# A change to a kernel

A Trainium2 kernel in raw Bass. Each change is traced through the code before it is run; then its result is given, and at the end why.

## The inputs

From the reference program:

~~~python
D_MODEL = 1024
BATCH = 1
SEQ = 256
DEPTH = 2
DEC_BATCH = 8
DEC_SEQ = 4
PAST_LEN = 1024
PAGE_SIZE = 128
N_HEADS = 16
N_KV_HEADS = 4
HEAD_DIM = D_MODEL // N_HEADS
Q_PER_KV = N_HEADS // N_KV_HEADS
IDX_HEADS = 16
IDX_DIM = 64
TOPK_MAX = 256
Q_BLOCK = 128
ATTN_SCALE = HEAD_DIM ** -0.5
INDEX_SCALE = (IDX_HEADS ** -0.5) * (IDX_DIM ** -0.5)
Q_COLS = N_HEADS * HEAD_DIM
KV_COLS = N_KV_HEADS * HEAD_DIM
QI_COLS = IDX_HEADS * IDX_DIM
IN_SPLITS = (Q_COLS, KV_COLS, KV_COLS, QI_COLS, IDX_DIM, IDX_HEADS)
IN_COLS = Q_COLS + 2 * KV_COLS + QI_COLS + IDX_DIM + IDX_HEADS
SSM_GROUP = 16
SSM_GROUPS = D_MODEL // SSM_GROUP
SSM_STATE = 64
DT_MIN = 0.001
DT_MAX = 0.1
D_FF = 2816
N_EXPERTS = 8
TOP_K_EXPERTS = 2
D_FF_EXPERT = 2816
N_ATTN_LAYERS = (DEPTH + 1) // 2
N_SSM_LAYERS = DEPTH // 2
RMS_EPS = 1e-6
kernel_name = "dsa_s5_hybrid_decode_step"
~~~

The reference program's inputs, by name, type and shape:

~~~text
x_prompt: float32 [1, 256, 1024]
x_sample: float32 [8, 4, 1024]
cache_k: float32 [1, 80, 128, 4, 64]
cache_v: float32 [1, 80, 128, 4, 64]
cache_kidx: float32 [1, 80, 128, 64]
state_s5_re: float32 [1, 8, 64, 64]
state_s5_im: float32 [1, 8, 64, 64]
page_table: int32 [8, 8]
attn_norm_g: float32 [1, 1024]
attn_w_in: float32 [1, 1024, 2640]
attn_g_q: float32 [1, 64]
attn_g_k: float32 [1, 64]
attn_g_kidx: float32 [1, 64]
attn_w_o: float32 [1, 1024, 1024]
dense_norm_g: float32 [1, 1024]
dense_w_gate: float32 [1, 1024, 2816]
dense_w_up: float32 [1, 1024, 2816]
dense_w_down: float32 [1, 2816, 1024]
s5_norm_g: float32 [1, 1024]
s5_w_in: float32 [1, 1024, 1024]
s5_a_re: float32 [1, 64, 64]
s5_a_im: float32 [1, 64, 64]
s5_log_dt: float32 [1, 64]
s5_b_re: float32 [1, 64, 64, 16]
s5_b_im: float32 [1, 64, 64, 16]
s5_c_re: float32 [1, 64, 16, 64]
s5_c_im: float32 [1, 64, 16, 64]
s5_d: float32 [1, 1024]
s5_w_glu: float32 [1, 1024, 2048]
moe_norm_g: float32 [1, 1024]
moe_w_router: float32 [1, 1024, 8]
moe_b_router: float32 [1, 8]
moe_w_gate: float32 [1, 8, 1024, 2816]
moe_w_up: float32 [1, 8, 1024, 2816]
moe_w_down: float32 [1, 8, 2816, 1024]
~~~

## The kernel

This version passes the check below. Parts that the changes do not touch are left out, as marked.

~~~python
import math
import numpy as np
import concourse.bass as bass
from concourse import mybir
P = 128
F32, F32R, BF16, I32 = mybir.dt.float32, mybir.dt.float32r, mybir.dt.bfloat16, mybir.dt.int32
ALU, ACT, AX = mybir.AluOpType, mybir.ActivationFunctionType, mybir.AxisListType
D, KD = 1024, 8
TP, NB, TS = 256, 8, 4
NS = NB * TS
T = TP + NS
BLK = [(0, 128), (128, 128), (256, NS)]
NPG, PG = 8, 128
PAST = NPG * PG
NKEY = PAST + NS
POOL = 80
H, G, HD = 16, 4, 64
TOPK_P, TOPK_S = 64, 256
IDX_SCALE = (16 ** -0.5) * (64 ** -0.5)
ATT_SCALE = HD ** -0.5
FF, NF = 2816, 22
NE = 8
SJ = 32
L = 128
EPS = 1e-6
NEG, GONE = -1.0e30, -3.0e38
CAP = 128
ROUNDS = 3
CH, UNIT, RING = 1024, 3072, 6
U_IN, U_WO, U_GU, U_DN, U_S5 = 0, 7, 10, 25, 33
# ... lines 31 to 36 stand in the diff
SLOT_USES = [len(range(s, NF, MSLOTS)) for s in range(MSLOTS)]
Y_BANKS = (0, 1, 2, 3, 4, 7)
def layout(parts):
    at, n = {}, 0
    for name, size in parts:
        at[name] = (n, size)
        n += size
    return at, n
CONST, NCONST = layout([("ident", 128), ("ones", 128), ("pair", 128), ("iota", 128), ("before", 128),
                        ("nc01", 512), ("wsel", 128), ("nmask", 32)])
CONSTB, NCONSTB = layout([("negid", 128), ("rows", 512)])
PARAM, NPARAM = layout([("g0", 8), ("g1", 8), ("g2", 8), ("g3", 8), ("gq", 1), ("dskip", 8), ("gk", 64),
                        ("gki", 64), ("br", 8), ("are", 32), ("aim", 32), ("ldt", 32), ("wr", 64)])
S5P, NS5P = layout([("bre", 512), ("bim", 512), ("s0", 512)])
A_CONST = 0
A_CONSTB = A_CONST + NCONST
A_PARAM = A_CONSTB + NCONSTB // 2
A_X = A_PARAM + NPARAM
A_XN = A_X + KD * T
# ... lines 56 to 62 stand in the diff
B_Q = B_KI + T
B_QB = B_Q + KD * T
B_KT = B_QB + NB * 64
B_KN = B_KT + 2 * T
B_VN = B_KN + 768
B_KIN = B_VN + 768
B_ST = B_KIN + 432
B_KV = B_ST + 128
B_PB = B_KV + 8192
N_PB = 4448
B_SC = B_PB + N_PB
B_SEL = B_SC + NKEY
B_SCP = B_SEL + NKEY // 2
B_SELP = B_SCP + 512
B_END = B_SELP + 256
D_H = A_PH
# ... lines 79 to 85 stand in the diff
S_S5P = S_XS + 2 * SJ * 32
S_END = S_S5P + NS5P
S_U = A_PH
S_AB = S_U + KD * T
S_G = S_AB + 1024
S_GS = S_G + 512
S_PO = S_GS + 512
# ... lines 93 to 95 left out
M_XN = A_PH
M_RT = M_XN + 3 * D
N_RT = 640
M_S = M_RT + N_RT
M_SG = M_S + 3 * CAP
M_ST = M_SG + 3 * CAP
M_SI = M_ST + T
M_H = M_SI + 2 * CAP
# ... lines 104 to 110 stand in the diff
def build(nc, dr):
    up = lambda n: (n + 31) // 32 * 32
    arena_at = up(nc.sbuf_base)
    arena = nc.alloc_sbuf_tensor("arena", [P, A_END], F32)
    ring_at = up(nc.sbuf_base)
# ... lines 116 to 121 stand in the diff
    counts = nc.alloc_sbuf_tensor("counts", [1, 1], I32)
    ps = nc.alloc_psum_tensor("ps", [P, 8, 512], F32)
    def v(off, *dims):
        n = math.prod(dims)
        a = arena[:, off:off + n]
        if len(dims) == 1:
            return a
        names = "abcdef"[:len(dims)]
        return a.rearrange(f"p ({' '.join(names)}) -> p {' '.join(names)}", **dict(zip(names, dims)))
# ... lines 131 to 137 left out
    def const(name):
# ... lines 139 to 146 left out
    ident, ones, pairsum, iota, before = (const(x) for x in ("ident", "ones", "pair", "iota", "before"))
# ... lines 148 to 153 left out
    x, xn, rstd = v(A_X, KD, T), v(A_XN, KD, T), v(A_RS, T)
    qi, qib = v(B_QI, KD, TP), v(B_QIB, NB, 2, 8, TS)
    kit, q, qb = v(B_KI, T), v(B_Q, KD, T), v(B_QB, NB, 2, 2, G, TS)
    kt = v(B_KT, 2, T)
    kn, vn, kin = v(B_KN, 3, 256), v(B_VN, 3, 256), v(B_KIN, 3, 144)
    st = v(B_ST, 128)
    kidx = v(B_KV, NB, PAST)
# ... lines 161 to 165 left out
    sc = v(B_SC, NKEY)
    sel = vb(B_SEL, NKEY)
    scp = v(B_SCP, 2, TP)
    selp = vb(B_SELP, 2, TP)
    hT, sg = v(D_H, NF, T), v(D_SG, 2, T)
    cs = v(D_CS, 2, SJ, L)
    ct = v(S_CT, 3, SJ, 32)
    bt = v(S_BT, 2, KD, 128)
    xs = v(S_XS, 2, SJ, NS)
# ... lines 175 to 179 left out
    xnat = v(M_XN, 3, D)
# ... lines 181 to 185 left out
    xg_hi, xg_lo, ht_hi, ht_lo = (part(x, k) for x, k in (("xg_hi", KD), ("xg_lo", KD), ("ht_hi", 2), ("ht_lo", 2)))
    wg_hi, wd_hi = part("wg_hi", 2), part("wd_hi", 2)
# ... lines 188 to 191 left out
    def sp_(i, n=1):
        return v(A_SP + SJ * i, n * SJ)
    (DT, LR, LI, MAG, KK, RED, SINT, COST, ABR, ABI, DEN, FR, FI, T1, T2, T3, T4, T5) = range(18)
    PWR, CARRY, LASTG, FIN, EPSC = 18, 20, 22, 24, 26
    def ringc(n, part):
        return ring[:, n % RING, part * CH:(part + 1) * CH].rearrange("p (k m) -> p k m", k=KD)
    def past_keys(b):
        if b // 2 in (0, 3):
            return v(B_KV + (b % 2) * 4096, 2, PAST)
        return ring[:, KV_SLOTS[b // 2][2 * (b % 2)], 0:2 * PAST].rearrange("p (a k) -> p a k", a=2)
    def past_values(b, j):
        if b // 2 in (0, 3):
            return v(B_KV + (b % 2) * 4096 + 2048 + j * 256, 256)
        slots = KV_SLOTS[b // 2]
# ... lines 206 to 220 stand in the diff
    def moe_slot_lo(s):
        return ring_lo[:, s, :] if s < RING else more_lo[:, s - RING, :]
    block = nc.Block()
    block.__enter__()
    def page(eng, b, j):
        i = b * NPG + j
        return eng.value_load(pages[0:1, i:i + 1], min_val=0, max_val=POOL - 1)
    def kv_place_free(eng, bp):
        if bp == 0:
            eng.wait_ge(S["idx"], 4)
        elif bp == 1:
# ... lines 232 to 244 stand in the diff
            sp.dma_start(ring[:, n % RING, :], dr["wpre"][n]).then_inc(S[f"ld{n % RING}"], 16)
        for n in range(U_WO):
            load_unit(n)
        for b in range(NB):
            if b % 2 == 0:
                kv_place_free(sp, b // 2)
            for j in range(NPG):
                r = page(sp, b, j)
                sp.dma_start(past_keys(b)[:, :, j * PG:(j + 1) * PG],
                             dr["ck"][bass.ds(r, 1)].rearrange("a p c k -> p (a c) k")
                             ).then_inc(S[f"k_in{b // 2}"], 16)
        sp.wait_ge(S["so_mm"], 3)
        for n in range(U_WO, U_WO + 6):
            load_unit(n)
        sp.wait_ge(S["so_mm"], 4)
        sp.dma_start(v(S_S5P, NS5P), dr["s5p"]).then_inc(S["s5p"], 16)
        for n in range(U_WO + 6, U_PRE):
            if n == U_S5 + 1:
                sp.wait_ge(S["tab"], 1)
                sp.dma_start(v(S_CT, 2, SJ, 32), dr["s5c"]).then_inc(S["s5c"], 16)
# ... lines 265 to 290 left out
        for i, (t0, nt) in enumerate(BLK):
            sp.wait_ge(S["fin_c"], 2 * (i + 1))
            sp.dma_start(dr["y"][t0:t0 + nt, :], v(M_XN, 3, D)[0:nt, i, :]).then_inc(S["out"], 16)
        sp.wait_ge(S["out"], 16 * 3)
        sp.wait_ge(S["act"], 16 * ACT_STORES)
    @block.tensor
    def _(pe):
        mm = nc.tensor.matmul
        def unit_in(n):
            pe.wait_ge(S[f"ld{n % RING}"], 16 * (n // RING + 1))
        def norm_sums(i):
            pe.wait_ge(S["sq"], i + 1)
            for k in range(KD):
                m = mm(ps[:, 7, 0:T], ones, xn[:, k, :], start=(k == 0), stop=(k == KD - 1))
            m.then_inc(S["ss"], 1)
        def project(out, chunk, i=None):
            for k in range(KD):
                if i is not None:
# ... lines 309 to 315 stand in the diff
                unit_in(c // 3)
            if c >= 4:
                pe.wait_ge(S["qi_ev"], c - 3)
            m = project(ps[:, c % 4, 0:T], ringc(c // 3, c % 3), 0 if c == 0 else None)
            m.then_inc(S["qi_mm"], 1)
            if c % 3 == 2:
                pe.wait_ge(S["qi_mm"], c + 1)
                pe.sem_inc(S["unit"], 1)
        for i, (t0, nt) in enumerate(BLK):
# ... lines 325 to 327 left out
            m.then_inc(S["ki_mm"], 1)
        pe.wait_ge(S["ki_mm"], 3)
        pe.sem_inc(S["unit"], 1)
        def q_chunk(c):
            n, part = U_IN + (CQ + c) // 3, (CQ + c) % 3
            unit_in(n)
            if c < 4:
                pe.wait_ge(S["qi_ev"], 4 + c + 1)
# ... lines 336 to 340 left out
                pe.sem_inc(S["unit"], 1)
# ... lines 342 to 345 left out
            nc.tensor.transpose(ps[:, 4, t0:t0 + nt], kin[0:nt, i, 0:128], ident[0:nt, 0:nt]).then_inc(S["ki_tr"], 1)
# ... lines 347 to 367 left out
        for part, (c0, nn) in enumerate(((0, 512), (512, 512), (1024, NS))):
# ... lines 369 to 386 left out
        pe.sem_inc(S["unit"], 2)
        for hf in range(2):
# ... lines 389 to 478 left out
        def s_values(bp):
            pe.wait_ge(S["sl_n"], bp + 1)
            pr = prob[bp % 2]
            for gi, blocks in enumerate(((0, 1, 2, 3), (4, 5, 6, 7), (8,))):
# ... lines 483 to 491 left out
                m.then_inc(S["st_mm"], 1)
            pe.wait_ge(S["st_c"], 3 * bp + 3)
            pe.wait_ge(S[f"v_in{bp}"], 16 * 2 * NPG)
            pt = probt[bp % 2]
            for b2 in range(2):
                for p in range(2):
                    col = 64 * b2 + 32 * p
                    o = ps[:, 3 * (bp % 2) + 2, 128 + col:128 + col + 32]
                    for j in range(9):
                        nk = 128 if j < 8 else NS
                        w = past_values(2 * bp + b2, j)[:, p * 128:(p + 1) * 128] if j < 8 else vn[0:NS, 2, p * 128:(p + 1) * 128]
                        m = mm(o, w, pt[0:nk, j, col:col + 32], start=(j == 0), stop=(j == 8))
            m.then_inc(S["so_mm"], 1)
        for bp in (0, 2):
            s_logits(bp)
            s_logits(bp + 1)
            s_values(bp)
            s_values(bp + 1)
        pe.wait_ge(S["so"], 4)
# ... lines 511 to 520 stand in the diff
        norm_sums(1)
        for f in range(NF):
# ... lines 523 to 532 stand in the diff
                    pe.sem_inc(S["unit"], 1)
        for mch in range(8):
            n = U_DN + mch
            unit_in(n)
            if mch >= 2:
                pe.wait_ge(S["dn"], mch - 1)
            w = ring[:, n % RING, 0:NF * 128].rearrange("p (k m) -> p k m", k=NF)
            for f in range(NF):
                if mch == 0:
                    pe.wait_ge(S["h"], f + 1)
                m = mm(ps[:, 6 + mch % 2, 0:T], w[:, f, :], hT[:, f, :], start=(f == 0), stop=(f == NF - 1))
            m.then_inc(S["dn_mm"], 1)
            pe.wait_ge(S["dn_mm"], mch + 1)
            pe.sem_inc(S["unit"], 1)
# ... lines 547 to 556 stand in the diff
                pe.sem_inc(S["unit"], 1)
        pe.wait_ge(S["bd"], 1)
        for part in range(2):
            if part:
                pe.wait_ge(S["bd"], 2)
            for mch in range(8):
                m = nc.tensor.transpose(ps[:, 2 * part + mch // 4, (mch % 4) * 128:(mch % 4) * 128 + 128],
                                        nbd[:, 4 * mch:4 * mch + 4].rearrange("p a b c -> p (a b c)"), ident)
            m.then_inc(S["bt_mm"], 1)
        pe.wait_ge(S["u"], 8)
        pe.wait_ge(S["bt"], 2)
        pe.wait_ge(S["ctn"], 1)
        def s_in(i):
# ... lines 570 to 572 left out
            if i >= 4:
                pe.wait_ge(S["pin"], i - 3)
            if i >= SJ + 4:
                pe.wait_ge(S["xs"], i - SJ - 3)
# ... lines 577 to 580 left out
        def s_out(i):
# ... lines 582 to 591 left out
            mm(o, ct[:, 1, j, :], pb[:, 0, :], start=False, stop=True).then_inc(S["y_mm"], 1)
# ... lines 593 to 597 left out
        pe.wait_ge(S["hs"], 1)
        for mch in range(8):
            for qd in range(4):
                j = 4 * mch + qd
                o = ps[32 * qd:32 * qd + 32, 6, mch * NS:(mch + 1) * NS]
                mm(o, ct[:, 0, j, :], xs[:, 0, j, :], start=True, stop=False)
                m = mm(o, ct[:, 1, j, :], xs[:, 1, j, :], start=False, stop=True)
        m.then_inc(S["ys_mm"], 1)
        pe.wait_ge(S["z"], 16)
        pe.wait_ge(S["zs"], 1)
        for mch in range(8):
            if mch >= 2:
                pe.wait_ge(S["glu"], mch - 1)
# ... lines 611 to 618 stand in the diff
        norm_sums(3)
        pe.wait_ge(S["xn"], 32)
        for i, (t0, nt) in enumerate(BLK):
            for k in range(KD):
                m = mm(ps[0:nt, 6, i * 8:i * 8 + 8], xn[:, k, t0:t0 + nt], wr[:, k, :], start=(k == 0), stop=(k == KD - 1))
        m.then_inc(S["rl_mm"], 1)
        for i, (t0, nt) in enumerate(BLK):
            for hf in range(2):
                b = 2 * i + hf
                if b == 0:
                    pe.wait_ge(S["glu"], 8)
                for k in range(4):
                    m = nc.tensor.transpose(ps[0:nt, b, k * 128:(k + 1) * 128], xn[:, 4 * hf + k, t0:t0 + nt], ident)
                m.then_inc(S["xt_mm"], 1)
        pe.wait_ge(S["route"], 1)
# ... lines 634 to 640 left out
        m.then_inc(S["pos_mm"], 1)
        def gather(n):
            pe.wait_ge(S["mS"], n + 1)
            for k in range(KD):
# ... lines 645 to 647 left out
                if k % 4 == 3:
                    m.then_inc(S["mg_mm"], 1)
        def expert(n):
            pe.wait_ge(S["xg_lo"], n * 2 + 2)
            def gate_up(j):
                if j == 2:
                    pe.wait_ge(S["macc"], n * 8 + 5)
                if j > 2:
                    pe.wait_ge(S["mh"], n * NF + (j - 2))
# ... lines 657 to 663 stand in the diff
                    mm(o, xg_hi[:, k, :], lo[:, c], start=False, stop=False)
                    m = mm(o, xg_lo[:, k, :], wg_hi[:, j % 2, c], start=False, stop=(k == KD - 1))
                m.then_inc(S["mgu"], 1)
            def turn(j):
                pe.wait_ge(S["mh"], n * NF + (j + 1))
                if j >= 2:
                    pe.wait_ge(S["ht_lo"], n * NF + (j - 1))
                nc.tensor.transpose(ps[:, 5 + j % 2, 0:CAP], he[:, j % 2, :], ident).then_inc(S["ht_mm"], 1)
            def down(j):
                pe.wait_ge(S["ht_lo"], n * NF + (j + 1))
                pe.wait_ge(S["wd_lo"], n * NF + (j + 1))
                if j == 0:
                    pe.wait_ge(S["macc"], n * 8 + 7)
                lo = moe_slot_lo(j % MSLOTS)[:, 2 * CH:3 * CH]
# ... lines 678 to 683 left out
                m.then_inc(S["unit"], 1)
# ... lines 685 to 707 left out
        pe.wait_ge(S["cnt"], 1)
# ... lines 709 to 712 left out
        pe.wait_ge(S["moe_end"], 1)
        for i, (t0, nt) in enumerate(BLK):
            for hf in range(2):
# ... lines 716 to 718 left out
                m.then_inc(S["fin_mm"], 1)
    @block.scalar
    def _(act):
        a = nc.scalar.activation
        cp = nc.scalar.copy
        eps = sp_(EPSC)[:, 0:1]
        def norm(i):
            a(xn.rearrange("p a b -> p (a b)"), x.rearrange("p a b -> p (a b)"), ACT.Square).then_inc(S["sq"], 1)
            act.wait_ge(S["ss"], i + 1)
# ... lines 728 to 735 stand in the diff
        act.wait_ge(S["s5a"], 1)
        a(sp_(MAG), sp_(LR), ACT.Exp).then_inc(S["s5b"], 1)
        act.wait_ge(S["s5a"], 2)
        a(sp_(SINT), sp_(RED), ACT.Sin)
        a(sp_(COST), sp_(T1), ACT.Sin).then_inc(S["s5b"], 1)
        act.wait_ge(S["z_bd"], 1)
        for c in range(8):
            act.wait_ge(S["qi_mm"], c + 1)
            b = ps[:, c % 4, :]
            cp(qi[:, c, :], b[:, 0:TP])
# ... lines 746 to 748 left out
            m.then_inc(S["qi_ev"], 1)
        for i, (t0, nt) in enumerate(BLK):
            act.wait_ge(S["ki_mm"], i + 1)
            if i:
                act.wait_ge(S["ki_ev"], i)
            cp(kin[0:nt, i, 0:64], ps[0:nt, 4 + i, 0:64])
            a(kin[0:nt, i, 128:144], ps[0:nt, 4 + i, 64:80], ACT.Copy, scale=IDX_SCALE)
            a(st[0:nt, 16:80], ps[0:nt, 4 + i, 0:64], ACT.Square, accum_out=st[0:nt, i:i + 1]).then_inc(S["ki_ev"], 1)
# ... lines 757 to 779 left out
        for hf in range(2):
# ... lines 781 to 808 left out
        def p_exp(i):
# ... lines 810 to 817 left out
            for g in range(G):
                m = a(v(B_PB + (i % 2) * 1024, G, 256)[:, g, 0:nk],
                      ps[:, 2 * (i % 2) + g // 2, (g % 2) * 256:(g % 2) * 256 + nk], ACT.Exp,
                      bias=stt[:, 4 + g:5 + g], scale=ATT_SCALE, accum_out=stt[:, 8 + g:9 + g])
# ... lines 822 to 833 left out
        def s_exp(bp):
            act.wait_ge(S["sl_mx"], bp + 1)
            if bp == 0:
                act.wait_ge(S["po_mm"], 8)
            if bp >= 2:
                act.wait_ge(S["st_mm"], 3 * (bp - 1))
            b = ps[:, 3 * (bp % 2):3 * (bp % 2) + 3, :].rearrange("p a b -> p (a b)")
            stt = st[:, 64 + 16 * (bp % 2):80 + 16 * (bp % 2)]
            a(prob[bp % 2], b[:, 0:NKEY], ACT.Exp, bias=stt[:, 1:2], scale=ATT_SCALE, accum_out=stt[:, 2:3]
              ).then_inc(S["sl_e"], 1)
        def s_turn(bp):
            for gi in range(3):
                k = 3 * bp + gi
                act.wait_ge(S["st_mm"], k + 1)
                if gi == 0 and bp >= 2:
                    act.wait_ge(S["so_mm"], bp - 1)
                pt = probt[bp % 2].rearrange("p a b -> p (a b)")
                if gi < 2:
                    cp(pt[:, gi * 512:gi * 512 + 512], ps[:, 6 + k % 2, :]).then_inc(S["st_c"], 1)
                else:
                    cp(pt[0:NS, 1024:1152], ps[0:NS, 6 + k % 2, 0:128]).then_inc(S["st_c"], 1)
        for bp in (0, 2):
            s_exp(bp)
# ... lines 857 to 874 stand in the diff
            cp(bt[:, part].rearrange("p a b -> p (a b)"),
               ps[:, 2 * part:2 * part + 2, :].rearrange("p a b -> p (a b)")).then_inc(S["bt"], 1)
        for i in range(2 * SJ + 8):
            if SJ <= i < 2 * SJ:
                act.wait_ge(S["pin"], i + 1)
                cp(xs[:, :, i - SJ, :], ps[:, i % 4, 0:2 * (L + NS)].rearrange("p (a t) -> p a t", a=2)[:, :, L:L + NS]
                   ).then_inc(S["xs"], 1)
            k = i - 2
            if 0 <= k < 2 * SJ:
                act.wait_ge(S["gs"], k + 1)
                if k == SJ:
                    act.wait_ge(S["carry"], 1)
                gv = v(S_GS + (k % 2) * 256, 2, L)
                cp(v(A_SP + SJ * LASTG, 2, SJ)[:, :, k % SJ], gv[:, :, L - 1]).then_inc(S["last"], 1)
            zi = i // 4 - 2
            if i % 4 == 3 and 0 <= zi < 16:
                act.wait_ge(S["zin"], zi + 1)
                bk, mch = zi // 8, zi % 8
# ... lines 893 to 899 stand in the diff
            a(v(S_G, 2, T)[:, mch % 2, :], ps[:, 2 + mch % 2, 0:T], ACT.Sigmoid).then_inc(S["gsg"], 1)
        act.dma_start(dr["s5p_out"], v(A_SP + SJ * FIN, 2 * SJ)).then_inc(S["act"], 16)
        for part in range(2):
            act.dma_start(dr["s5s_out"][part], v(S_PO, 2, SJ, NB)[:, part]).then_inc(S["act"], 16)
        act.wait_ge(S["glu"], 8)
        norm(3)
        for b in range(6):
            i, hf = b // 2, b % 2
            nt = BLK[i][1]
            act.wait_ge(S["xt_mm"], b + 1)
            m = cp(xnat[0:nt, i, hf * 512:(hf + 1) * 512], ps[0:nt, b, :])
        m.then_inc(S["xnat"], 1)
        act.wait_ge(S["rexp"], 1)
        lg = v(M_RT, 3, 8)
        for i in range(3):
            m = a(v(M_RT + 48, 3, 8)[:, i, :], lg[:, i, :], ACT.Exp, bias=v(M_RT + 72, 3, 8)[:, i, 0:1])
        m.then_inc(S["rexp"], 1)
        def gathered(n):
            for hf in range(2):
                act.wait_ge(S["mg_mm"], n * 2 + (hf + 1))
                cp(xg_hi[:, 4 * hf:4 * hf + 4, :].rearrange("p a b -> p (a b)"), ps[:, 5 + hf, :]
                   ).then_inc(S["xg_hi"], 1)
        def gate_up_high(n, j):
# ... lines 923 to 929 stand in the diff
            for j in range(NF + 1):
                if j < NF:
                    act.wait_ge(S["mgu"], n * NF + (j + 1))
                    if j > 1:
                        act.wait_ge(S["mh"], n * NF + (j - 1))
                    a(sil[:, j % 2, :], ps[:, j % 3, 0:CAP], ACT.Silu).then_inc(S["msil"], 1)
                if j >= 1:
                    act.wait_ge(S["ht_mm"], n * NF + j)
                    if j >= 3:
                        act.wait_ge(S["unit"], n * NF + (U_PRE + j - 2))
                    cp(ht_hi[:, (j - 1) % 2, :], ps[:, 5 + (j - 1) % 2, 0:CAP]).then_inc(S["ht_hi"], 1)
                if j + 2 < NF:
                    gate_up_high(n, j + 2)
                if j < NF:
                    if j >= 2:
                        act.wait_ge(S["unit"], n * NF + (U_PRE + j - 1))
                    cp(wd_hi[:, j % 2, :], moe_slot(j % MSLOTS)[:, 2 * CH:3 * CH]).then_inc(S["wd_hi"], 1)
                if j == 5:
                    act.wait_ge(S["mSt"], n + 1)
                    cp(gatedT, ps[:, 7, 0:T]).then_inc(S["mStc"], 1)
# ... lines 950 to 958 left out
        for b in range(6):
            i, hf = b // 2, b % 2
            nt = BLK[i][1]
            act.wait_ge(S["fin_mm"], b + 1)
            cp(xnat[0:nt, i, hf * 512:(hf + 1) * 512], ps[0:nt, Y_BANKS[b], :]).then_inc(S["fin_c"], 1)
    @block.vector
    def _(dve):
        V = nc.vector
        chained = [0]
        def link(ins):
            chained[0] += 1
            ins.then_inc(S["dve"], 1)
            dve.wait_ge(S["dve"], chained[0])
        V.memset(sp_(EPSC)[:, 0:1], EPS).then_inc(S["bias"], 1)
        link(V.memset(v(B_KN, B_KV - B_KN), 0.0))
        def norm(i):
            dve.wait_ge(S["rt"], i + 1)
            link(V.reciprocal(rstd, rstd))
# ... lines 977 to 983 stand in the diff
        def ts(o, a_, s1, op0, s2=None, op1=None):
            if op1 is None:
                link(V.tensor_scalar(sp_(o), sp_(a_), s1, None, op0))
            else:
                link(V.tensor_scalar(sp_(o), sp_(a_), s1, s2, op0, op1))
        def reduce_angle(o, src):
            big = 1.5 * 2.0 ** 23
            ts(T2, src, 1.0 / (2 * math.pi), ALU.mult, big, ALU.add)
            ts(T2, T2, big, ALU.subtract)
# ... lines 993 to 999 left out
        dve.wait_ge(S["s5b"], 1)
        link(V.tensor_tensor(sp_(LR), param("are"), sp_(DT), ALU.mult))
        V.tensor_tensor(sp_(LI), param("aim"), sp_(DT), ALU.mult).then_inc(S["s5a"], 1)
        dve.wait_ge(S["s5a"], 1)
# ... lines 1004 to 1006 left out
        dve.sem_inc(S["s5a"], 1)
# ... lines 1008 to 1033 left out
        for b2 in range(2):
            for r in range(2):
                dst = st[0:NS, :].rearrange("p (b r c t) -> p b r c t", b=2, r=2, c=8)[:, b2, r]
# ... lines 1037 to 1057 left out
        for hf in range(2):
# ... lines 1059 to 1064 left out
            dve.sem_inc(S["q_n"], 1)
# ... lines 1066 to 1106 left out
            V.tensor_scalar(stt[:, 4:8], stt[:, 0:4], ATT_SCALE, None, ALU.mult).then_inc(S["pl_mx"], 1)
# ... lines 1108 to 1129 left out
        V.tensor_scalar(sel[0:NS, :], sc[0:NS, :], -2.0e38, None, ALU.is_gt).then_inc(S["sel"], 1)
        def s_max(bp):
            stt = st[:, 64 + 16 * (bp % 2):80 + 16 * (bp % 2)]
            b = ps[:, 3 * (bp % 2):3 * (bp % 2) + 3, :].rearrange("p a b -> p (a b)")
            dve.wait_ge(S["sl_mm"], bp + 1)
            link(V.tensor_reduce(stt[:, 0:1], b[:, 0:NKEY], AX.X, ALU.max, negate=True))
            V.tensor_scalar(stt[:, 1:2], stt[:, 0:1], ATT_SCALE, None, ALU.mult).then_inc(S["sl_mx"], 1)
            dve.wait_ge(S["sl_e"], bp + 1)
            link(V.reciprocal(stt[:, 3:4], stt[:, 2:3]))
            V.tensor_scalar(prob[bp % 2], prob[bp % 2], stt[:, 3:4], None, ALU.mult).then_inc(S["sl_n"], 1)
        def s_done(bp):
            dve.wait_ge(S["so_mm"], bp + 1)
            for r in range(2):
                o = slice(64 * r, 64 * r + 64)
                for b2 in range(2):
                    t0 = TP + (2 * bp + b2) * TS
                    src = ps[o, 3 * (bp % 2) + 2, 128 + 64 * b2:192 + 64 * b2].rearrange(
                        "q (p r g t) -> q p r g t", p=2, r=2, g=G)[:, :, r]
                    dst = xn[o, :, t0:t0 + TS].rearrange("q (p g) t -> q p g t", p=2)
                    m = V.tensor_copy(dst, src)
            m.then_inc(S["so"], 1)
        for bp in (0, 2):
            s_max(bp)
# ... lines 1153 to 1187 stand in the diff
        frb = sp_(FR).unsqueeze(2).broadcast_to([P, SJ, 16])
        fib = sp_(FI).unsqueeze(2).broadcast_to([P, SJ, 16])
        for part in range(2):
            V.tensor_tensor(t1, nbim if part else nbre, frb, ALU.mult)
            link(V.tensor_tensor(t2, nbre if part else nbim, fib, ALU.mult))
            if part:
                dve.wait_ge(S["bt_mm"], 1)
            for g2 in range(2):
                o = slice(64 * g2, 64 * g2 + 64)
                link(V.tensor_tensor(nbd[o, :, g2, :], t1[o], t2[o], ALU.add if part else ALU.subtract))
            dve.sem_inc(S["bd"], 1)
        dve.wait_ge(S["s5c"], 16)
        link(V.tensor_scalar(ct[:, 2], ct[:, 0], -1.0, None, ALU.mult))
        V.tensor_scalar(ct[:, 1], ct[:, 1], -1.0, None, ALU.mult).then_inc(S["ctn"], 1)
        link(V.memset(v(A_SP + SJ * CARRY, 2 * SJ), 0.0))
        carry = v(A_SP + SJ * CARRY, 2, SJ)
# ... lines 1204 to 1221 left out
        def sum_in(i):
            ab, gin = v(S_AB + (i % 2) * 512, 2, 2, L), v(S_G + (i % 2) * 256, 2, L)
# ... lines 1224 to 1227 left out
            V.tensor_tensor(gin[:, 1], ab[:, 0, 1], ab[:, 1, 0], ALU.subtract).then_inc(S["gin"], 1)
        def scan(i):
            j = i % SJ
            gin, gs = v(S_G + (i % 2) * 256, 2, L), v(S_GS + (i % 2) * 256, 2, L)
# ... lines 1232 to 1237 left out
            V.tensor_tensor_scan(gs[:, 1], mg, gin[:, 1], carry[:, 1, j:j + 1], ALU.mult, ALU.add).then_inc(S["gs"], 1)
# ... lines 1239 to 1266 left out
        dve.wait_ge(S["gs"], 2 * SJ)
        for t in range(TS):
            hr, hi = (s0[:, 0], s0[:, 1]) if t == 0 else (xv[:, 0, :, :, t - 1], xv[:, 1, :, :, t - 1])
            for part in range(2):
                V.tensor_tensor(ta, hi if part else hr, abr, ALU.mult)
                link(V.tensor_tensor(tb, hr if part else hi, abi, ALU.mult))
                link(V.tensor_tensor(ta, ta, tb, ALU.add if part else ALU.subtract))
                link(V.tensor_tensor(xv[:, part, :, :, t], xv[:, part, :, :, t], ta, ALU.add))
        dve.sem_inc(S["hs"], 1)
        for zi in range(14, 16):
            z_in(zi)
        dve.wait_ge(S["y_mm"], 64)
        dve.wait_ge(S["po_out"], 64)
        link(V.tensor_copy(v(S_PO, 2, SJ, NB), xv[:, :, :, :, TS - 1]))
        dve.wait_ge(S["ys_mm"], 1)
        dve.wait_ge(S["z"], 16)
# ... lines 1283 to 1289 stand in the diff
            V.tensor_tensor(x[:, mch, :], x[:, mch, :], sgm, ALU.add).then_inc(S["glu"], 1)
        norm(3)
        R = lambda k: v(M_RT + 24 * k, 3, 8)
        lg, selm, ex, mx, gt, eq, comb, pos = (R(k) for k in range(8))
        link(V.memset(v(M_RT, N_RT), 0.0))
        dve.wait_ge(S["rl_mm"], 1)
        for i, (t0, nt) in enumerate(BLK):
            link(V.tensor_tensor(lg[0:nt, i, :], ps[0:nt, 6, i * 8:i * 8 + 8], param("br")[0:nt, :], ALU.add))
# ... lines 1298 to 1308 left out
        V.tensor_tensor(selm, gt, eq, ALU.add).then_inc(S["route"], 1)
        dve.wait_ge(S["route"], 1)
        link(V.tensor_scalar(mx, mx, -1.0, None, ALU.mult))
        dve.sem_inc(S["rexp"], 1)
# ... lines 1313 to 1326 left out
        V.tensor_copy(counts[0:1, 0:1], v(M_RT + 216, 1)[0:1, :]).then_inc(S["cnt"], 1)
        dve.wait_ge(S["cnt"], 1)
        dve.wait_ge(S["act"], 16 * ACT_STORES)
        dve.wait_ge(S["xnat"], 1)
        posr, selr, comr = (v(M_RT + o, 80) for o in (240, 320, 400))
        def select(n):
# ... lines 1333 to 1337 left out
                                    comr[0:nt, bass.ds(c, 1)], ALU.is_equal, ALU.mult)
            m.then_inc(S["mS"], 1)
        def gathered(n):
            for hf in range(2):
                dve.wait_ge(S["xg_hi"], n * 2 + (hf + 1))
                k = slice(4 * hf, 4 * hf + 4)
                V.tensor_tensor(xg_lo[:, k, :], ps[:, 5 + hf, :].rearrange("p (a b) -> p a b", a=4), xg_hi[:, k, :],
# ... lines 1345 to 1354 stand in the diff
            for j in range(NF + 1):
                if j < NF:
                    dve.wait_ge(S["msil"], n * NF + (j + 1))
                    if j >= 2:
                        dve.wait_ge(S["ht_mm"], n * NF + (j - 1))
                    V.tensor_tensor(he[:, j % 2, :], sil[:, j % 2, :], ps[:, j % 3, CAP:2 * CAP], ALU.mult
                                    ).then_inc(S["mh"], 1)
                if j >= 1:
                    dve.wait_ge(S["ht_hi"], n * NF + j)
                    if j >= 3:
                        dve.wait_ge(S["unit"], n * NF + (U_PRE + j - 2))
                    V.tensor_tensor(ht_lo[:, (j - 1) % 2, :], ps[:, 5 + (j - 1) % 2, 0:CAP], ht_hi[:, (j - 1) % 2, :],
                                    ALU.subtract).then_inc(S["ht_lo"], 1)
                if j + 2 < NF:
                    gate_up_low(n, j + 2)
                if j == 6:
                    dve.wait_ge(S["mSt"], n + 1)
                    select(n + 1)
            dve.wait_ge(S["unit"], n * NF + (U_PRE + NF))
            V.tensor_copy(yn, ps[:, 3:5, :].rearrange("p a b -> p (a b)")
                          ).then_inc(S["my"], 1)
            gathered(n + 1)
            for k in range(KD):
                dve.wait_ge(S["msc_mm"], n * KD + (k + 1))
                V.tensor_tensor(x[:, k, :], x[:, k, :], ps[:, SCATTER_BANKS[k % 4], 0:T], ALU.add
                                ).then_inc(S["macc"], 1)
        dve.sem_inc(S["macc"], KD)
# ... lines 1382 to 1385 left out
        more = dve.value_load(counts[0:1, 0:1], min_val=0, max_val=T)
        with dve.If(more > CAP):
            with dve.Fori(NE, ROUNDS * NE) as n:
                expert(n)
        V.memset(v(M_RT, 1), 0.0).then_inc(S["moe_end"], 1)
    @block.gpsimd
    def _(pool):
# ... lines 1393 to 1399 stand in the diff
                pool.dma_start(kidx[:, b, j * PG:(j + 1) * PG],
                               dr["cki"][bass.ds(r, 1)].rearrange("a p k -> p (a k)")).then_inc(S["kidx"], 16)
        for b in range(NB):
            if b % 2 == 0:
                kv_place_free(pool, b // 2)
            for j in range(NPG):
# ... lines 1406 to 1411 stand in the diff
            if i >= 2:
                pool.wait_ge(S["y_mm"], i - 1)
            gs = v(S_GS + (i % 2) * 256, 2, L)
            g.tensor_tensor(v(S_PO + (i % 2) * 512, 2, 2, L), gs.unsqueeze(1).broadcast_to([P, 2, 2, L]),
                            cs[:, :, j].unsqueeze(2).broadcast_to([P, 2, 2, L]), ALU.mult).then_inc(S["po_out"], 1)
        def expert(n):
            for j in range(NF):
                pool.wait_ge(S["wd_hi"], n * NF + (j + 1))
                c = slice(2 * CH, 3 * CH)
                g.tensor_tensor(moe_slot_lo(j % MSLOTS)[:, c], moe_slot(j % MSLOTS)[:, c], wd_hi[:, j % 2, :],
                                ALU.subtract).then_inc(S["wd_lo"], 1)
        with pool.Fori(0, NE) as n:
            expert(n)
        pool.wait_ge(S["cnt"], 1)
# ... lines 1426 to 1454 left out
def lay_out(i):
# ... lines 1456 to 1472 left out
    wo = f["attn_w_o"][0][np.concatenate(order)]
# ... lines 1474 to 1480 left out
    for k in range(8):
        dn = wd[:, 128 * k:128 * k + 128].reshape(NF, P, 128).transpose(1, 0, 2).reshape(P, NF * 128)
# ... lines 1483 to 1491 left out
    for src, part in ((mg, 0), (mu, 1)):
# ... lines 1493 to 1522 left out
    sc = np.zeros((2, 2, 64, SJ, 2, 16), np.float32)
# ... lines 1524 to 1531 left out
def kernel(**inputs):
# ... lines 1533 to 1536 left out
    dr = {k: nc.dram_tensor(k, a.shape, mybir.dt.from_np(a.dtype), kind="ExternalInput").ap() for k, a in arrays.items()}
    for k, shape in OUTS.items():
        dr[k] = nc.dram_tensor(k, shape, F32, kind="ExternalOutput").ap()
# ... lines 1540 to 1544 left out
    sp = r["s5p_out"].reshape(2, 64, 2, SJ).transpose(2, 3, 0, 1).reshape(2, 1, 1, 64, 64)
    ss = r["s5s_out"].reshape(2, 2, 64, SJ, NB).transpose(0, 4, 3, 1, 2).reshape(2, 1, NB, 64, 64)
# ... lines 1547 to 1551 left out
~~~

## The check

Each version is built for the chip and then run in the instruction-level simulator with its race detector on. The run must end, and the outputs must be finite and agree with the reference within bounds. A version can fail by a data race, a semaphore race, a deadlock, NaN or inf, wrong values, a read of memory that it has not written, or a refusal by the build. The simulator fills memory that was never written with NaN and refuses most reads of bytes that still belong to an earlier tile.

## Change 1, to the kernel above

~~~diff
--- before.py
+++ after.py
@@ -31,6 +31,7 @@
 U_PRE = 41
 MSLOTS = 8
 KV_SLOTS = {1: (4, 5, 0), 2: (1, 2, 3)}
+C_GU, C_U, C_GL, C_END = 8, 52, 60, 76
 CQI, CKI, CQ, CK, CV = 0, 8, 9, 17, 19
 ACT_STORES = 12
 SCATTER_BANKS = (2, 3, 4, 7)
@@ -56,7 +57,7 @@
 A_RS = A_XN + KD * T
 A_SP = A_RS + T
 N_SP = 40 * SJ
-A_PH = A_SP + N_SP
+A_PH = (A_SP + N_SP + 7) // 8 * 8
 B_QI = A_PH
 B_QIB = B_QI + KD * TP
 B_KI = B_QIB + NB * 64
@@ -79,7 +80,8 @@
 D_SG = D_H + NF * T
 D_CS = D_SG + 2 * T
 D_TMP = D_CS + 2 * SJ * L
-D_END = D_TMP + SJ * L
+D_XH = D_TMP + SJ * L
+D_END = D_XH + KD * T
 S_CT = D_CS + 2 * SJ * L
 S_BT = S_CT + 3 * SJ * 32
 S_XS = S_BT + 2 * KD * 128
@@ -104,7 +106,7 @@
 M_YN = M_H + 2 * CAP
 SPLIT, NSPLIT = layout([("xg_hi", KD * CAP), ("xg_lo", KD * CAP), ("ht_hi", 2 * CAP), ("ht_lo", 2 * CAP),
                         ("wg_hi", 4 * CH), ("wd_hi", 2 * CH)])
-M_SPLIT = M_YN + D
+M_SPLIT = (M_YN + D + 7) // 8 * 8
 M_RING = M_SPLIT + NSPLIT
 M_END = M_RING + (MSLOTS - RING) * UNIT
 A_END = max(B_END, D_END, S_END, M_END)
@@ -116,6 +118,10 @@
     ring = nc.alloc_sbuf_tensor("ring", [P, RING, UNIT], F32)
     split = nc.alloc_sbuf_tensor_at("split", [P, NSPLIT], F32R, offset=arena_at + 4 * M_SPLIT, align_bytes=4)
     ring_lo = nc.alloc_sbuf_tensor_at("ring_lo", [P, RING, UNIT], F32R, offset=ring_at)
+    chunk_hi = nc.alloc_sbuf_tensor("chunk_hi", [P, 2, CH], F32R)
+    xn_lo_at = nc.alloc_sbuf_tensor_at("xn_lo", [P, KD, T], F32R, offset=arena_at + 4 * A_XN, align_bytes=4)
+    xn_hi_at = nc.alloc_sbuf_tensor_at("xn_hi", [P, KD, T], F32R, offset=arena_at + 4 * D_XH, align_bytes=4)
+    z_hi_at = nc.alloc_sbuf_tensor_at("z_hi", [P, KD, T], F32R, offset=arena_at + 4 * S_U, align_bytes=4)
     more_lo = nc.alloc_sbuf_tensor_at("more_lo", [P, MSLOTS - RING, UNIT], F32R, offset=arena_at + 4 * M_RING,
                                       align_bytes=4)
     pages = nc.alloc_sbuf_tensor("pages", [1, NB * NPG], I32)
@@ -206,15 +212,15 @@
         if b % 2 == 0:
             return ring[:, slots[1], j * 256:(j + 1) * 256]
         return ring[:, slots[j // 4], 2048 + (j % 4) * 256:2304 + (j % 4) * 256]
-    names = """const xin pages ld0 ld1 ld2 ld3 ld4 ld5 moe_in0 moe_in1 moe_in2 moe_in3 moe_in4 moe_in5 moe_in6 moe_in7
-        moe_in8 moe_in9 moe_in10 unit sq ss rt xn bias qi_mm qi_ev z_bd ki_mm ki_ev ki_rt kin ki_tr ki_tc
-        kidx idx relu wrep wr_mm wsel sc_mm sc sel q_mm q_ev q_sq q_ss q_rt q_st q_n qb kv_mm kv_ev kv_rt
-        kv_v kn kt_mm kt pi_mm pi_relu pi_acc selp pl_mm pl_mx pl_e pl_n pt_mm pt_c po_mm po k_in0 k_in1
-        k_in2 k_in3 v_in0 v_in1 v_in2 v_in3 sl_mm sl_mx sl_e sl_n st_mm st_c so_mm so wo_mm wo gu_mm gsil h
-        dn_mm dn s5p s5c s5a s5b tab u_mm u bd bt_mm bt ctn xg_hi xg_lo wg_hi wg_lo wd_hi wd_lo ht_mm ht_hi
-        ht_lo bu_mm pin gin gs po_out y_mm zin z last carry xs hs ys_mm zs_in zs gl_mm gsg glu xt_mm xnat
-        rl_mm route pos_mm rexp cnt mS mSt mStc mg_mm mgu msil mh my msc_mm macc moe_end fin_mm fin_c out
-        dve act""".split()
+    names = """const ld0 ld1 ld2 ld3 ld4 ld5 moe_in0 moe_in1 moe_in2 moe_in3 moe_in4 moe_in5 moe_in6 moe_in7 moe_in8
+        moe_in9 moe_in10 unit sq ss rt xn bias qi_mm qi_ev z_bd ki_mm ki_ev ki_rt kin ki_tr ki_tc kidx idx
+        relu wrep wr_mm wsel sc_mm sc sel q_mm q_ev q_sq q_ss q_rt q_st q_n qb kv_mm kv_ev kv_rt kv_v kn
+        kt_mm kt pi_mm pi_relu pi_acc selp pl_mm pl_mx pl_e pl_n pt_mm pt_c po_mm po k_in0 k_in1 k_in2 k_in3
+        v_in0 v_in1 v_in2 v_in3 sl_mm sl_mx sl_e sl_n st_mm st_c so_mm so wo_mm wo gu_mm gsil h dn_mm dn s5p
+        s5c s5a s5b tab u_mm u bd bt_mm bt ctn chunk_hi chunk_lo xn_hi xn_lo rot xg_hi xg_lo wd_hi wd_lo
+        ht_mm ht_hi ht_lo bu_mm pin gin gs po_out y_mm zin z last carry xs hs ys_mm zs_in zs gl_mm gsg glu
+        xt_mm xnat rl_mm route pos_mm rexp cnt mS mSt mStc mg_mm mgu msil mh my msc_mm macc moe_end fin_mm
+        fin_c out dve act""".split()
     S = {n: nc.alloc_semaphore(n) for n in names}
     def moe_slot(s):
         return ring[:, s, :] if s < RING else v(M_RING + (s - RING) * UNIT, UNIT)
@@ -232,13 +238,21 @@
             eng.wait_ge(S["unit"], 7)
         elif bp == 3:
             eng.wait_ge(S["so_mm"], 1)
+    def split_chunk(c):
+        if c < C_GU:
+            return U_WO + c // 3, c % 3, "wo_mm", c + 1
+        if c < C_U:
+            return U_GU + (c - C_GU) // 3, (c - C_GU) % 3, "gu_mm", c - C_GU + 1
+        if c < C_GL:
+            return U_S5 + (c - C_U) // 3, (c - C_U) % 3, "u_mm", c - C_U + 1
+        return U_S5 + (8 + c - C_GL) // 3, (8 + c - C_GL) % 3, "gl_mm", c - C_GL + 1
     @block.sync
     def _(sp):
         sp.dma_start(arena[:, A_PARAM:A_PARAM + NPARAM], dr["params"]).then_inc(S["const"], 16)
         sp.dma_start(arena[:, A_CONST:A_CONST + NCONST], dr["consts"]).then_inc(S["const"], 16)
         sp.dma_start(arena[:, A_CONSTB:A_CONSTB + NCONSTB // 2], dr["constsb"]).then_inc(S["const"], 16)
-        sp.dma_start(arena[:, A_X:A_X + KD * T], dr["xt"]).then_inc(S["xin"], 16)
-        sp.dma_start(pages[0:1, :], dr["page_table"]).then_inc(S["pages"], 16)
+        sp.dma_start(arena[:, A_X:A_X + KD * T], dr["xt"]).then_inc(S["const"], 16)
+        sp.dma_start(pages[0:1, :], dr["page_table"]).then_inc(S["const"], 16)
         def load_unit(n):
             if n >= RING:
                 sp.wait_ge(S["unit"], n - RING + 1)
@@ -309,7 +323,19 @@
                     pe.wait_ge(S["xn"], KD * i + k + 1)
                 m = mm(out, chunk[:, k, :], xn[:, k, :], start=(k == 0), stop=(k == KD - 1))
             return m
-        pe.wait_ge(S["const"], 48)
+        def project_split(out, c, run=None, hi=xn_hi_at):
+            n, part, _, _ = split_chunk(c)
+            pe.wait_ge(S["chunk_lo"], c + 1)
+            lo = ring_lo[:, n % RING, part * CH:(part + 1) * CH]
+            for k in range(KD):
+                if run is not None:
+                    pe.wait_ge(S["xn_lo"], KD * run + k + 1)
+                w = slice(k * 128, (k + 1) * 128)
+                mm(out, chunk_hi[:, c % 2, w], hi[:, k, :], start=(k == 0), stop=False)
+                mm(out, lo[:, w], hi[:, k, :], start=False, stop=False)
+                m = mm(out, chunk_hi[:, c % 2, w], xn_lo_at[:, k, :], start=False, stop=(k == KD - 1))
+            return m
+        pe.wait_ge(S["const"], 80)
         norm_sums(0)
         for c in range(8):
             if c % 3 == 0:
@@ -511,10 +537,9 @@
         pe.wait_ge(S["po"], 8)
         for mch in range(8):
             n, part = U_WO + mch // 3, mch % 3
-            unit_in(n)
             if mch >= 4:
                 pe.wait_ge(S["wo"], mch - 3)
-            project(ps[:, mch % 4, 0:T], ringc(n, part)).then_inc(S["wo_mm"], 1)
+            project_split(ps[:, mch % 4, 0:T], mch, 0 if mch == 0 else None).then_inc(S["wo_mm"], 1)
             if part == 2 or mch == 7:
                 pe.wait_ge(S["wo_mm"], mch + 1)
                 pe.sem_inc(S["unit"], 1)
@@ -523,10 +548,9 @@
             for w in range(2):
                 c = 2 * f + w
                 n, part = U_GU + c // 3, c % 3
-                unit_in(n)
                 if f >= 3:
                     pe.wait_ge(S["h"], f - 2)
-                m = project(ps[:, 3 * w + f % 3, 0:T], ringc(n, part), 1 if c == 0 else None)
+                m = project_split(ps[:, 3 * w + f % 3, 0:T], C_GU + c, 1 if c == 0 else None)
                 m.then_inc(S["gu_mm"], 1)
                 if part == 2 or c == 2 * NF - 1:
                     pe.wait_ge(S["gu_mm"], c + 1)
@@ -547,10 +571,9 @@
         norm_sums(2)
         for mch in range(8):
             n, part = U_S5 + mch // 3, mch % 3
-            unit_in(n)
             if mch >= 2:
                 pe.wait_ge(S["u"], mch - 1)
-            m = project(ps[:, 4 + mch % 2, 0:T], ringc(n, part), 2 if mch == 0 else None)
+            m = project_split(ps[:, 4 + mch % 2, 0:T], C_U + mch, 2 if mch == 0 else None)
             m.then_inc(S["u_mm"], 1)
             if part == 2:
                 pe.wait_ge(S["u_mm"], mch + 1)
@@ -611,8 +634,8 @@
             for w in range(2):
                 c = 8 + 2 * mch + w
                 n, part = U_S5 + c // 3, c % 3
-                unit_in(n)
-                project(ps[:, 2 * w + mch % 2, 0:T], ringc(n, part)).then_inc(S["gl_mm"], 1)
+                project_split(ps[:, 2 * w + mch % 2, 0:T], C_GL + 2 * mch + w, 3 if mch + w == 0 else None, z_hi_at
+                              ).then_inc(S["gl_mm"], 1)
                 if part == 2:
                     pe.wait_ge(S["gl_mm"], 2 * mch + w + 1)
                     pe.sem_inc(S["unit"], 1)
@@ -657,7 +680,7 @@
                 lo = moe_slot_lo(j % MSLOTS)[:, 0:2 * CH]
                 for k in range(KD):
                     if k % 4 == 0:
-                        pe.wait_ge(S["wg_lo"], n * (2 * NF) + (2 * j + k // 4 + 1))
+                        pe.wait_ge(S["chunk_lo"], n * (2 * NF) + (C_END + 2 * j + k // 4 + 1))
                     c = slice(k * 256, (k + 1) * 256)
                     o = ps[:, j % 3, 0:256]
                     mm(o, xg_hi[:, k, :], wg_hi[:, j % 2, c], start=(k == 0), stop=False)
@@ -728,8 +751,17 @@
             if i:
                 act.wait_ge(S["xn"], KD * i)
             a(rstd, ps[:, 7, 0:T], ACT.Sqrt, bias=eps, scale=1.0 / D).then_inc(S["rt"], 1)
-        act.wait_ge(S["xin"], 16)
-        act.wait_ge(S["const"], 48)
+        def chunk_high(c):
+            n, part, _, _ = split_chunk(c)
+            act.wait_ge(S[f"ld{n % RING}"], 16 * (n // RING + 1))
+            if c >= 2:
+                _, _, sem, count = split_chunk(c - 2)
+                act.wait_ge(S[sem], count)
+            cp(chunk_hi[:, c % 2, :], ring[:, n % RING, part * CH:(part + 1) * CH]).then_inc(S["chunk_hi"], 1)
+        def input_high(dst):
+            for k in range(KD):
+                cp(dst[:, k, :], xn[:, k, :]).then_inc(S["xn_hi"], 1)
+        act.wait_ge(S["const"], 80)
         act.wait_ge(S["bias"], 1)
         norm(0)
         a(sp_(DT), param("ldt"), ACT.Exp).then_inc(S["s5b"], 1)
@@ -857,18 +889,35 @@
             s_exp(bp + 1)
             s_turn(bp)
             s_turn(bp + 1)
+        chunk_high(0)
+        chunk_high(1)
+        act.wait_ge(S["so"], 4)
+        act.wait_ge(S["po"], 8)
+        input_high(xn_hi_at)
+        for c in range(2, C_GU + 2):
+            chunk_high(c)
         act.wait_ge(S["wo"], 8)
         act.wait_ge(S["act"], 16 * 9)
         norm(1)
+        act.wait_ge(S["xn"], KD * 2)
+        input_high(xn_hi_at)
         for f in range(NF):
+            for w in range(2):
+                if C_GU + 2 * f + w + 2 < C_U:
+                    chunk_high(C_GU + 2 * f + w + 2)
             act.wait_ge(S["gu_mm"], 2 * f + 1)
             if f >= 2:
                 act.wait_ge(S["h"], f - 1)
             a(sg[:, f % 2, :], ps[:, f % 3, 0:T], ACT.Silu).then_inc(S["gsil"], 1)
+        chunk_high(C_U)
+        chunk_high(C_U + 1)
         act.wait_ge(S["dn"], 8)
         norm(2)
+        act.wait_ge(S["xn"], KD * 3)
+        input_high(xn_hi_at)
         for mch in range(8):
             act.wait_ge(S["u_mm"], mch + 1)
+            chunk_high(C_U + mch + 2)
             cp(u[:, mch, :], ps[:, 4 + mch % 2, 0:T]).then_inc(S["u"], 1)
         for part in range(2):
             act.wait_ge(S["bt_mm"], part + 1)
@@ -893,7 +942,13 @@
                 a(xn[:, mch, bk * L:(bk + 1) * L], v(S_Z, 2, L)[:, zi % 2, :], ACT.Gelu_apprx_tanh).then_inc(S["z"], 1)
         act.wait_ge(S["zs_in"], 1)
         a(xn[:, :, TP:T], v(S_Z, KD, NS), ACT.Gelu_apprx_tanh).then_inc(S["zs"], 1)
+        act.wait_ge(S["z"], 16)
+        act.wait_ge(S["zs"], 1)
+        input_high(z_hi_at)
         for mch in range(8):
+            for c in (C_GL + 2 * mch + 2, C_GL + 2 * mch + 3):
+                if c < C_END:
+                    chunk_high(c)
             act.wait_ge(S["gl_mm"], 2 * mch + 2)
             if mch >= 2:
                 act.wait_ge(S["glu"], mch - 1)
@@ -923,7 +978,7 @@
             act.wait_ge(S[f"moe_in{j % MSLOTS}"], n * (16 * SLOT_USES[j % MSLOTS]) + 16 * (j // MSLOTS + 1))
             for hf in range(2):
                 c = slice(hf * CH, (hf + 1) * CH)
-                cp(wg_hi[:, j % 2, c], moe_slot(j % MSLOTS)[:, c]).then_inc(S["wg_hi"], 1)
+                cp(wg_hi[:, j % 2, c], moe_slot(j % MSLOTS)[:, c]).then_inc(S["chunk_hi"], 1)
         def expert(n):
             gate_up_high(n, 0)
             gate_up_high(n, 1)
@@ -977,7 +1032,17 @@
             for k in range(KD):
                 V.scalar_tensor_tensor(out=xn[:, k, :], in0=x[:, k, :], scalar=gains[i][:, k:k + 1], in1=rstd,
                                        op0=ALU.mult, op1=ALU.mult).then_inc(S["xn"], 1)
-        dve.wait_ge(S["const"], 48)
+        def chunk_low(c):
+            n, part, _, _ = split_chunk(c)
+            w = slice(part * CH, (part + 1) * CH)
+            dve.wait_ge(S["chunk_hi"], c + 1)
+            V.tensor_tensor(ring_lo[:, n % RING, w], ring[:, n % RING, w], chunk_hi[:, c % 2, :], ALU.subtract
+                            ).then_inc(S["chunk_lo"], 1)
+        def input_low(run, hi):
+            for k in range(KD):
+                dve.wait_ge(S["xn_hi"], KD * run + k + 1)
+                V.tensor_tensor(xn_lo_at[:, k, :], xn[:, k, :], hi[:, k, :], ALU.subtract).then_inc(S["xn_lo"], 1)
+        dve.wait_ge(S["const"], 80)
         norm(0)
         def tt(o, a_, b_, op):
             link(V.tensor_tensor(sp_(o), sp_(a_), sp_(b_), op))
@@ -1153,35 +1218,35 @@
             s_max(bp + 1)
             s_done(bp)
             s_done(bp + 1)
+        chunk_low(0)
+        chunk_low(1)
+        input_low(0, xn_hi_at)
         for mch in range(8):
             dve.wait_ge(S["wo_mm"], mch + 1)
+            chunk_low(mch + 2)
             V.tensor_tensor(x[:, mch, :], x[:, mch, :], ps[:, mch % 4, 0:T], ALU.add).then_inc(S["wo"], 1)
         dve.wait_ge(S["act"], 16 * 9)
         norm(1)
+        input_low(1, xn_hi_at)
         def h_chunk(f):
             dve.wait_ge(S["gsil"], f + 1)
             dve.wait_ge(S["gu_mm"], 2 * f + 2)
             V.tensor_tensor(hT[:, f, :], sg[:, f % 2, :], ps[:, 3 + f % 3, 0:T], ALU.mult).then_inc(S["h"], 1)
-        def rotations(w, part):
-            c0, s0_ = cs[:, 0], cs[:, 1]
-            if w == 0:
-                link(V.tensor_copy(cs[:, part, :, 0], sp_(SINT if part else COST)))
-                return
-            t1, t2 = (v(D_TMP + i * SJ * L // 2, SJ * w).rearrange("p (a b) -> p a b", a=SJ) for i in range(2))
-            cw = c0[:, :, w - 1:w].broadcast_to([P, SJ, w])
-            sw = s0_[:, :, w - 1:w].broadcast_to([P, SJ, w])
-            V.tensor_tensor(t1, s0_[:, :, 0:w] if part else c0[:, :, 0:w], cw, ALU.mult)
-            link(V.tensor_tensor(t2, c0[:, :, 0:w] if part else s0_[:, :, 0:w], sw, ALU.mult))
-            link(V.tensor_tensor(cs[:, part, :, w:2 * w], t1, t2, ALU.add if part else ALU.subtract))
         for f in range(NF):
+            for w in range(2):
+                if C_GU + 2 * f + w + 2 < C_U:
+                    chunk_low(C_GU + 2 * f + w + 2)
             h_chunk(f)
-            if 2 <= f < 18:
-                rotations((1 << ((f - 2) // 2)) // 2, f % 2)
-        dve.sem_inc(S["tab"], 1)
         for mch in range(8):
             dve.wait_ge(S["dn_mm"], mch + 1)
             V.tensor_tensor(x[:, mch, :], x[:, mch, :], ps[:, 6 + mch % 2, 0:T], ALU.add).then_inc(S["dn"], 1)
+            if mch == 6:
+                chunk_low(C_U)
+                chunk_low(C_U + 1)
         norm(2)
+        input_low(2, xn_hi_at)
+        for c in range(C_U + 2, C_GL + 2):
+            chunk_low(c)
         dve.wait_ge(S["s5p"], 16)
         link(V.memset(v(S_NB, 1024), 0.0))
         t1, t2 = v(S_AB, SJ, 16), v(S_G, SJ, 16)
@@ -1283,7 +1348,11 @@
         zs = v(S_Z, KD, NS)
         link(V.tensor_tensor(zs, u[:, :, TP:T], param("dskip").unsqueeze(2).broadcast_to([P, KD, NS]), ALU.mult))
         V.tensor_tensor(zs, zs, ps[:, 6, 0:KD * NS].rearrange("p (a b) -> p a b", a=KD), ALU.add).then_inc(S["zs_in"], 1)
+        input_low(3, z_hi_at)
         for mch in range(8):
+            for c in (C_GL + 2 * mch + 2, C_GL + 2 * mch + 3):
+                if c < C_END:
+                    chunk_low(c)
             sgm = v(S_G, 2, T)[:, mch % 2, :]
             dve.wait_ge(S["gsg"], mch + 1)
             link(V.tensor_tensor(sgm, sgm, ps[:, mch % 2, 0:T], ALU.mult))
@@ -1345,10 +1414,10 @@
                                 ALU.subtract).then_inc(S["xg_lo"], 1)
         def gate_up_low(n, j):
             for hf in range(2):
-                dve.wait_ge(S["wg_hi"], n * (2 * NF) + (2 * j + hf + 1))
+                dve.wait_ge(S["chunk_hi"], n * (2 * NF) + (C_END + 2 * j + hf + 1))
                 c = slice(hf * CH, (hf + 1) * CH)
                 V.tensor_tensor(moe_slot_lo(j % MSLOTS)[:, c], moe_slot(j % MSLOTS)[:, c], wg_hi[:, j % 2, c],
-                                ALU.subtract).then_inc(S["wg_lo"], 1)
+                                ALU.subtract).then_inc(S["chunk_lo"], 1)
         def expert(n):
             gate_up_low(n, 0)
             gate_up_low(n, 1)
@@ -1393,7 +1462,7 @@
         g = nc.gpsimd
         g.memset(v(B_QIB, NB * 64), 0.0)
         g.memset(v(B_QB, NB * 64), 0.0).then_inc(S["z_bd"], 1)
-        pool.wait_ge(S["pages"], 16)
+        pool.wait_ge(S["const"], 80)
         for b in range(NB):
             for j in range(NPG):
                 r = page(pool, b, j)
@@ -1406,6 +1475,29 @@
                 r = page(pool, b, j)
                 pool.dma_start(past_values(b, j), dr["cv"][bass.ds(r, 1)].rearrange("a p c -> p (a c)")
                                ).then_inc(S[f"v_in{b // 2}"], 16)
+        turned = [0]
+        def turn_link(ins):
+            turned[0] += 1
+            ins.then_inc(S["rot"], 1)
+            pool.wait_ge(S["rot"], turned[0])
+        def rotations(w, part):
+            c0, s0_ = cs[:, 0], cs[:, 1]
+            if w == 0:
+                turn_link(g.tensor_copy(cs[:, part, :, 0], sp_(SINT if part else COST)))
+                return
+            t1, t2 = (v(D_TMP + i * SJ * L // 2, SJ * w).rearrange("p (a b) -> p a b", a=SJ) for i in range(2))
+            cw = c0[:, :, w - 1:w].broadcast_to([P, SJ, w])
+            sw = s0_[:, :, w - 1:w].broadcast_to([P, SJ, w])
+            g.tensor_tensor(t1, s0_[:, :, 0:w] if part else c0[:, :, 0:w], cw, ALU.mult)
+            turn_link(g.tensor_tensor(t2, c0[:, :, 0:w] if part else s0_[:, :, 0:w], sw, ALU.mult))
+            turn_link(g.tensor_tensor(cs[:, part, :, w:2 * w], t1, t2, ALU.add if part else ALU.subtract))
+        pool.wait_ge(S["s5b"], 3)
+        pool.wait_ge(S["wo"], 1)
+        pool.wait_ge(S["act"], 16 * 9)
+        for w in (0, 1, 2, 4, 8, 16, 32, 64):
+            for part in range(2):
+                rotations(w, part)
+        pool.sem_inc(S["tab"], 1)
         for i in range(2 * SJ):
             j = i % SJ
             pool.wait_ge(S["gs"], i + 1)
~~~

### Trace

1. Hunks in order.
 - Constants `C_GU, C_U, C_GL, C_END = 8, 52, 60, 76`.
 - `A_PH` and `M_SPLIT` rounded up to 8; `D_XH` added, `D_END` moved.
 - New `chunk_hi` [P, 2, 1024] F32R; views `xn_lo`, `xn_hi`, `z_hi`.
 - Semaphores: `xin`, `pages`, `wg_hi`, `wg_lo` go; `chunk_hi`, `chunk_lo`, `xn_hi`, `xn_lo`, `rot` come.
 - `split_chunk`; five input DMAs on `const`.
 - PE: `project_split` in WO, GU, S5 input and GLU; `unit_in` removed there; the MoE wait moves to `chunk_lo`.
 - ACT: `chunk_high`, `input_high`. DVE: `chunk_low`, `input_low`; rotations removed.
 - Pool: waits on `const`, and builds the rotations.

2. Space. `A_PH`: 1312+320+337+2304+2304+288+1280 = 8145, rounded to 8152. Relative ends: B 23328, D 21504, S 23808, M about 21152. The arena is 31960 words, 127840 bytes. The ring is 73728, `chunk_hi` 8192, `pages` 256, `counts` 4: about 210020 bytes. The Trainium skill's SBUF page gives about 208 KiB usable, 212992 bytes. It fits, with nearly 3 KiB left.

3. Does the shared `const` count permit an early pass? Five DMAs add 16 each, and the printed waits ask for 80, the whole sum. SP reads `pages` without its own wait, but its first `page` follows `kv_place_free(sp, 0)`, which waits `idx` 4. Those indices come from `kidx` loads that Pool issues after `const` 80. The read is ordered.

4. Chunk arithmetic. WO chunks 0..7 are units 7, 8, 9. GU's 44 chunks are units 10..24, chunk 51 being unit 24 part 1. S5 input chunks 52..59 are unit 33 part 0 to unit 35 part 1. GLU chunk 60 gives (8+0)//3 = 2, unit 35 part 2; chunk 75 gives unit 40 part 2. The total is 76 = `C_END`, so the first MoE waits at 77 match.

5. Chunk handshake. `ring_lo` has the ring's bytes, so `chunk_low` overwrites in place. ACT waits `ld`, copies, increments `chunk_hi`; DVE waits `c + 1`, subtracts, increments `chunk_lo`; PE waits `c + 1`. This replaces `unit_in` transitively, and covers PE's `chunk_hi` reads. For slot reuse, `chunk_high(c)` waits for chunk c-2's matmul count: c=2 waits `wo_mm` 1; c=10 waits `gu_mm` 1; c=60 waits `u_mm` 7; c=62 waits `gl_mm` 1. That matmul followed DVE's read of the same slot.

6. Can the three engines lock in WO? ACT runs chunks 0 and 1, the input, then chunks 2..9. DVE trip 0 waits `wo_mm` 1, then `chunk_low(2)`, whose high half needs the same `wo_mm` 1. Trip 7 handles chunk 9, unit 10, already in the loads of units 7..12. PE's trip 4 needs `wo` 1, set in DVE's trip 0. No cycle.

7. GU. At f=0 ACT does chunks 10 and 11 after `gu_mm` 1 and 2; DVE follows, then multiplies. At f=10 PE needs chunks 28 and 29, lowered in DVE's trip 9 before `h_chunk(9)`, and `h` 8, set in trip 7. At f=21 the index is 52 and the guard skips. ACT's next `chunk_high(52)` needs unit 33, whose load needs `unit` 28, reached after down chunk 2. Down chunks 0 to 2 need PE, DVE and loads already issuable, not ACT. DVE takes chunks 52 and 53 at `mch == 6`, both from unit 33. It proceeds.

8. S5 input and GLU. ACT trip 7 does chunk 61, unit 36, slot 0, free at `unit` 31. DVE lowers 54..61 in one run, while ACT's `u` copies wait on DVE only through PE's `u_mm`. The GLU loop repeats GU's shape, with DVE needing `gsg` only after its chunk_lows. Its last trip reaches index 76 and skips. No cycle.

9. Inputs. `xn_lo` sits on `xn`. Each `input_low` waits `xn_hi` 8·run+k+1, after ACT's read. PE waits `xn_lo` for the first chunk of each run. Runs 0..3 give totals 8, 16, 24, 32. `norm(1)`, `norm(2)` and `norm(3)` rewrite `xn` after `wo` 8, `dn` 8 and `glu` 8, each after PE's last read. `z_hi` lies on `u`; ACT waits `z` 16 and `zs` 1, and the last DVE read of `u` precedes `zs_in`. No live byte is hit.

10. `xn_hi` spans relative 19200..21504: over the tail of `B_PB`, part of `B_SC`, then `S_BT` and `S_XS`. ACT's first write follows `so` 4, hence `so_mm` 4 and all softmax and selection work. `bt` and `xs` are written by ACT after it waited `u_mm` 8. `S_S5P` starts at 22272, clear of it.

11. Rotations on Pool write `cs` at 6912..15104 and scratch at 15104..19200, over attention buffers. The waits `s5b` 3, `wo` 1 and `act` 144 place them after both sines, all attention readers and the stores. Each dependent step is closed by `turn_link`. `t1` has no increment of its own, but each Q7 core finishes its share in order, and `t2`'s completion joins all eight; every core reads its own partitions. All operands are SBUF.

12. Removing the DVE rotations removes its own ordering with `cs`. Who orders DVE's later reads? SP waits `tab` before the `s5c` load, and DVE waits `s5c` 16 before `sum_in`. Pool's own products follow its last link.

13. Does `bt` (18176..20224) collide with `t2` (17152..19200), since DVE reaches `bd` without waiting `s5c`? ACT's `chunk_high(55)` needs unit 34. The SP loop waits `tab` in the `n == U_S5 + 1` branch; the load line after it is left out, but as printed the branch opens that trip, so the load follows it. ACT, before writing `bt`, has therefore passed `tab`. The collision closes on that load.

14. Operands. `hi` is written as F32R by ACT and `lo` by DVE; outputs are 288 fp32 columns, one bank, with start on the first matmul and stop on the last. Three of the four partial products keep precision near fp32. `A_XN` is 4-byte aligned, as `align_bytes=4` and the skill's operand rule allow.

15. Forecast: no fault follows from the printed lines. The riskiest access is Pool's late scratch against ACT's `bt` copy, closed by the `tab` wait ahead of unit 34's load. Residual doubt lies in left-out lines and the narrow space margin.

Verdict before the run: it passes the check (chance of passing: 82 in 100).

### Result

The version passed the check.

## Why change 1 passed

A near version failed with a data race:

~~~text
RaceCondition: Single-core race (core 0)
WRITE(arena) without proper synchronization with prior op READ(arena) that updates act to 48, but this WRITE only waited on act >= 0. The prior op is SDMA packets on HWDGE queue of Activation (qActDynamicHW) engines 0,1,2,3,4,5,6,7,8,9,10,11,12,13,14,15 (#2 on engine 0).
Prior Instruction I-7920 : ACT DMACopy out=[dt.float32@kiout_set:[[64, 128], [1, 64]]] in=[dt.float32@arena_set+15928:[[31960, 128], [1, 64]]] queue=qActDynamicHW mode=Copy oob_is_err=True cce_op=AluOpType.bypass single_packet=False ant_dge_precooked=True  update:S[act]+=16
[cut]
~~~

From that version to this one:

~~~diff
--- before.py
+++ after.py
@@ -1494,4 +1494,5 @@
         pool.wait_ge(S["s5b"], 3)
         pool.wait_ge(S["wo"], 1)
+        pool.wait_ge(S["act"], 16 * 9)
         for w in (0, 1, 2, 4, 8, 16, 32, 64):
             for part in range(2):
~~~

The place most easily broken is the move of `rotations` from DVE to Pool. `cs` starts 6912 words after `A_PH` (8152) and runs to 15104. `B_KIN` lies at 7776, inside it. ACT's DMA stores read `kin` there.

In the kernel before the change, `rotations` ran on DVE after `dve.wait_ge(S["act"], 16 * 9)`, in one in-order queue, so that wait protected `cs`. Pool does not inherit it. `wo` 1 does not cover it either, since it proves DVE's work only up to its first WO trip, and DVE and ACT wait for `act` later. Pool's own `pool.wait_ge(S["act"], 16 * 9)` restores the order.

The near version lacks exactly that line. Its message names an ACT DMACopy to `kiout` reading `arena_set+15928`, which is 8152 + 7776 = `B_KIN`, updating `act` to 48, and a WRITE that "only waited on act >= 0". The writing instruction is cut. It is likely Pool's first `tensor_copy`: with `part` 0 and j = 7 it writes word 7808, inside the 64 words read from 7776.

The rule comes from the message, the code's layout and the Trainium skill's DMA page: a store's source is free once its full completion count has arrived.

The trace in hindsight. The forecast was right. Step 11 decided it: it lists "`act` 144" among Pool's waits and says it puts the rotations after "the stores", though it does not name `kin`. Step 15 ranked a different access as riskiest, the scratch against `bt`. Step 3 rests on left-out lines for where `idx` is raised, step 11 for some attention readers, and step 13 for the load line after the `tab` wait. The pass settles the doubts of step 15 about space and hidden lines as far as the build and simulator go; a run on a chip is not run.

To carry over. When work moves to another engine, list the waits its old queue had already passed, and check that the new queue waits, itself or through another engine's signal given after such a wait, for every DMA store still reading the bytes it overwrites.
